# A change to a kernel

A Trainium2 kernel in raw Bass. Each change is traced through the code before it is run; then its result is given, and at the end why.

## The inputs

From the reference program:

~~~python
D_MODEL = 1024
BATCH = 1
SEQ = 512
DEPTH = 2
CHUNK = 64
Q_BLOCK = 128
EPS = 1e-6
MLA_HEADS = 6
MLA_Q_RANK = 256
MLA_KV_RANK = 128
MLA_NOPE = 64
MLA_ROPE = 32
MLA_V = 64
ROPE_THETA = 10000.0
DIFF_HEADS = 6
DIFF_QK = 32
DIFF_V = 2 * DIFF_QK
CH_HEADS = 4
CH_HD = 64
CH_LEFT = 8
CH_BAND = (CH_LEFT + 1) * CHUNK
REL_MAX = 256
N_REL = REL_MAX + CHUNK
MLA_WIDTH = MLA_HEADS * MLA_V
DIFF_WIDTH = DIFF_HEADS * DIFF_V
CH_WIDTH = CH_HEADS * CH_HD
MIX_WIDTH = MLA_WIDTH + DIFF_WIDTH + CH_WIDTH
IN_MLA = MLA_Q_RANK + MLA_KV_RANK + MLA_ROPE
IN_DIFF = 2 * DIFF_HEADS * 2 * DIFF_QK + DIFF_HEADS * DIFF_V
IN_CH = 3 * CH_WIDTH
IN_WIDTH = IN_MLA + IN_DIFF + IN_CH
D_FF = 2816
CONV_W = 3
HEAD_DIM = 64
ROT_DIM = HEAD_DIM // 4
ROPE_THETA_2 = 500000.0
A_Q_HEADS = 8
A_KV_HEADS = 2
A_WINDOW = 128
B_GROUPS = ((128, 1), (512, 4), (2048, 16))
N_B_GROUPS = 3
B_HEADS_PER_GROUP = 4
D_FF_2 = 4 * D_MODEL
PLE_DIM = 256
N_BRANCHES = 2
LN_EPS = 1e-5
B_W = B_HEADS * HEAD_DIM
def setup_inputs(seed=0):
    out = dict(first_inputs(seed))
    for name, value in second_inputs(seed + 1).items():
        if name != "x":
            out[name + "_2"] = value
    return out
def setup_inputs(seed=0):
    import zlib
    import numpy as np
    out = dict(_drawn_inputs(seed))
    spreads = {}
    factors = {'attn_norm': 3.848,
     'mla_q_norm': 8.0,
     'mla_kv_norm': 5.795,
     'diff_norm': 24.944,
     'mla_out_norm': 23.451,
     'chunk_out_norm': 26.044,
     'ffn_norm': 7.211,
     'ffn_conv_b': 6.729,
     'final_norm': 82.061,
     'b_gate_2': 114.825,
     'a_sink_2': 200.0,
     'b_ple_gate_2': 5.865}
    for name, (base, spread) in spreads.items():
        noise = np.random.default_rng([zlib.crc32(name.encode()), seed]).standard_normal(out[name].shape)
        drawn = base * np.exp(spread * noise) if base else spread * noise
        out[name] = __import__('jax').numpy.asarray(drawn.astype(out[name].dtype))
    for name, factor in factors.items():
        out[name] = (out[name] * factor).astype(out[name].dtype)
    return out
~~~

## The kernel

This version passes the check below. Parts that the changes do not touch are left out, as marked.

~~~python
import math
from contextlib import ExitStack
import numpy as np
import concourse.bass as bass
from concourse import mybir
F32 = mybir.dt.float32
F32R = mybir.dt.float32r
I32 = mybir.dt.int32
U8 = mybir.dt.uint8
ALU = mybir.AluOpType
ACT = mybir.ActivationFunctionType
AX = mybir.AxisListType
P = 128
S = 512
NTB = S // P
D = 1024
NC_ = D // P
L = 2
EPS, LN_EPS = 1e-6, 1e-5
NEG = -1e30
UNIT = 1024
RING = 4
MLA_H, MLA_NOPE, MLA_ROPE, MLA_V = 6, 64, 32, 64
MLA_QK = MLA_NOPE + MLA_ROPE
DIFF_H, DIFF_QK, DIFF_V = 6, 32, 64
CH_H, CH_HD, CHUNK, REL_MAX = 4, 64, 64, 256
FF1, FF1_C = 2816, 22
FF1_GROUPS = (8, 8, 6)
A_QH, A_KVH, HD = 8, 2, 64
B_G, B_HG = 3, 4
B_RES = (1, 4, 4)
B_DIL = (1, 4, 16)
FF2_GROUPS = 4
PLE = 256
ALPHA = (2 * L) ** 0.25
UNITS_1 = 4 + 6 + 4 + 6 + 2 + 1 + 8 + 2 * FF1_C + 8 * len(FF1_GROUPS)
UNITS_2 = 17 + 8 + 24 + 8 + 16 * FF2_GROUPS + 10
N_UNITS = L * (UNITS_1 + UNITS_2)
_COLS = [("attn_norm", 8, L), ("ffn_norm", 8, L), ("q_norm", 2, L), ("kv_norm", 1, L), ("mla_out", 3, L),
         ("diff_norm", 3, L), ("ch_out", 2, L), ("conv", 4 * 44, L), ("final", 8, 1), ("lam", 128, L),
         ("b_gate", 16, L), ("b_ple", 8, L), ("ln1_g", 8, L), ("ln1_b", 8, L), ("ln2_g", 8, L), ("ln2_b", 8, L),
         ("sink", 8, L)]
COL = {}
_at = 0
for _n, _w, _l in _COLS:
    for _i in range(_l):
        COL[_n, _i] = _at
        _at += _w
N_ALL = _at
N_COLS = COL["b_gate", 0]
K1 = dict(mask=0, ident=512, halves=640, ones=642, inv=643, sign=644, qs=645)
N_K1 = 648
K2 = dict(wa=0, w0=384, w1=768, w2=896, cos=1024, sin=1536, own=2048, avg=2560, eps=2561, avg0=2563)
N_K2 = 2564
ORDER_1 = ["cq0", "ck0", "cc0", "cc1", "cc2", "dq1", "stats", "dk1", "kr", "sp0", "sp1", "dq2", "dk2", "cq1", "ck1",
           "Q0", "K0", "Q1", "V0", "V1", "Q2", "Q3", "K1", "Q4", "Q5", "K2", "V2", "V3"]
FULL = ["cq0", "ck0", "cc0", "cc1", "cc2", "dq1", "dk1", "kr", "dq2", "dk2", "cq1", "ck1"]
ITEM_AT = {24: "Q0", 25: "K0", 26: "Q1", 27: "V0", 28: "V1", 29: "Q2", 30: "Q3", 31: "K1", 32: "Q4", 33: "Q5", 34: "K2",
           35: "V2", 36: "V3"}
TILES_1 = 4 + len(ORDER_1) + 8 + 2 * FF1_C + 8 * len(FF1_GROUPS)
def tile_1(l, name):
    return l * TILES_1 + 4 + ORDER_1.index(name)
def diff_slope(h):
    return float(np.float32(2.0) ** np.float32(-8.0 * (h + 1) / DIFF_H))
BANK = []
for _n, _ring in ([(4, (0, 1, 2, 3)), (len(ORDER_1), (2, 3)), (8 + 2 * FF1_C + 8 * len(FF1_GROUPS), (2, 3, 0, 1))] * L
                  + [(5, (0, 1, 2, 3)), (12 + 2 * NC_, (2, 3)), (2 * NC_ + 8 + 16 * FF2_GROUPS + 16, (0, 1, 2, 3))] * L):
    BANK += [_ring[_i % len(_ring)] for _i in range(_n)]
USE = [BANK[:_i].count(BANK[_i]) for _i in range(len(BANK))]
class Seq:
    def __init__(self):
        self.unit = self.tile = self.part = self.vgrp = self.chunk = self.val = self.sq = self.norm = 0
        self.s = self.task = self.o = self.x = self.rope = self.kcopy = self.bca = self.bcd = self.mu = 0
        self.sink = self.on = self.chunks = self.root = self.mean = self.back = self.sd = self.var = self.sums = self.aux = self.quarter = self.pair = self.ln = self.sig = 0
    def freed(self, bank):
        return BANK[:self.tile].count(bank)
def pieces(n_tiles, its):
    at = [k * its // (4 * n_tiles) for k in range(4 * n_tiles)]
    return [at.count(it) for it in range(its)], at[3::4]
class Task:
    def __init__(self, maps, n, kind, scale, vs, base, oc, qb, first, last, **more):
        self.maps, self.n, self.kind, self.scale, self.vs = maps, n, kind, scale, vs
        self.base, self.oc, self.qb, self.first, self.last = base, oc, qb, first, last
        self.more = more
def build(nc, xt, weights, cols, k1, k2, relb, pos_row, pos_col, pt, out):
    ctx = ExitStack()
    with ctx:
        sem = lambda n: ctx.enter_context(nc.semaphore(n))
        start = (nc.sbuf_base + 63) // 64 * 64
        size = 229344 - start
        ctx.enter_context(nc.sbuf_tensor("arena", [P, size], U8))
        top = [start]
        def take(nbytes):
            at = top[0]
            top[0] += (nbytes + 31) // 32 * 32
            assert top[0] <= start + size, (top[0], start + size)
            return at
        def place(name, shape, dtype, at):
            return nc.alloc_sbuf_tensor_at(name, shape, dtype, offset=at)
        KB2 = 2048
        x = place("x", [P, NC_, S], F32, take(8 * KB2))
        buf_at = [take(16 * KB2), take(16 * KB2)]
        hi = [place(f"hi{b}", [P, NC_, S], F32R, buf_at[b]) for b in range(2)]
        lo = [place(f"lo{b}", [P, NC_, S], F32R, buf_at[b] + 8 * KB2) for b in range(2)]
        raw = [place(f"w_raw{i}", [P, UNIT], F32, take(4096)) for i in range(RING)]
        whi = [place(f"w_hi{i}", [P, UNIT], F32R, take(4096)) for i in range(RING)]
        wlo = [place(f"w_lo{i}", [P, UNIT], F32R, take(4096)) for i in range(RING)]
        sq = [place(f"sq{i}", [P, S], F32, take(KB2)) for i in range(4)]
        rx = place("rx", [P, S], F32, take(KB2))
        tmp = [place(f"tmp{i}", [P, S], F32, take(KB2)) for i in range(3)]
        col_at = take(4 * N_COLS)
# ... lines 112 to 123 left out
        gate_s += [place(f"gate{i}", [P, S], F32, g2_at + i * KB2) for i in range(3)]
        assert g2_at + 3 * KB2 <= tab_at + 8192 + 5120 + 2 * KB2 and N_COLS >= S and K1["ident"] >= S
        own_at = top[0]
        own = start + size - own_at
        def carve(at, limit):
            pos = [at]
            def f(name, shape, dtype=F32):
                n = (4 * int(np.prod(shape[1:])) + 31) // 32 * 32
                t = place(name, shape, dtype, pos[0])
                pos[0] += n
                assert pos[0] <= limit, (name, pos[0], limit)
                return t
            return f
        O1 = carve(own_at, own_at + own)
        dq = [O1(f"dq{i}", [P, S]) for i in range(3)]
        dk = [O1(f"dk{i}", [P, S]) for i in range(3)]
        vd = O1("vd", [P, NTB, 384])
        vc = O1("vc", [P, NTB, 256])
        cm_at = own_at + 6 * KB2 + 4 * 4 * 640
# ... lines 143 to 160 left out
        EARLY = 25
# ... lines 162 to 185 left out
        ps = ctx.enter_context(nc.psum_tensor("ps", [P, 8, 512], F32))
        S_BANK, TO_BANK, C_BANK = (4, 5, 6), (7, 0, 1), (2, 3, 2, 3, 2, 4, 5, 6)
        MD_BANK, W_BANK, OT_BANK = 4, 5, (6, 7, 0, 1, 4, 6)
# ... lines 189 to 206 left out
        spare = small[0:1, 300:301]
        ident = kc1[:, K1["ident"]:K1["ident"] + P]
        ones = kc1[:, K1["ones"]:K1["ones"] + 1]
        halves = kc1[:, K1["halves"]:K1["halves"] + 2]
        one_avg = kc2[:, K2["avg"]:K2["avg"] + 1]
        avg = one_avg.to_broadcast([P, P])
        avg_first = kc2[:, K2["avg0"]:K2["avg0"] + 1].to_broadcast([P, P])
        eps_of = lambda k: kc2[0:1, K2["eps"] + k:K2["eps"] + k + 1]
        root_row = tmp[2][0:1, :]
        def pcol(name, layer, j):
            c = COL[name, layer] + j
            if c < N_COLS:
                return col[:, c:c + 1]
            c += N_K2 - N_COLS
            return kc2[:, c:c + 1]
# ... lines 222 to 224 left out
        w_used = sem("w_used")
        part_done = sem("part_done")
        d_free = [sem(f"d_free{i}") for i in range(4)]
        v_free = sem("v_free")
# ... lines 229 to 251 left out
        rs_ready = sem("rs_ready")
# ... lines 253 to 261 left out
        act_step = sem("act_step")
        tab_ready = sem("tab_ready")
        tab_act = sem("tab_act")
        rope_done = sem("rope_done")
# ... lines 266 to 287 left out
        def natural_out(l):
            own_square = sq[(NC_ + (2 * NC_ + 3) * l + 3) % 4][:, :].rearrange("p (q c) -> p q c", q=NTB)
            own_query = dq[0][:, :].rearrange("p (q c) -> p q c", q=NTB)
            return ([own_square, vd[:, :, 0:P], vd[:, :, P:2 * P]], [vd[:, :, 2 * P:3 * P], vm[:, :, 0:P], vm[:, :, P:2 * P]],
                    [own_query, vc[:, :, 0:P]])
        def tasks_1(b, l):
            d, c_, m_ = [], [], []
            dn, mn, cn = natural_out(l)
            for h in range(DIFF_H):
                for qb in range(NTB):
# ... lines 298 to 303 left out
                    after = [tile_1(l, f"dq{h // 2}"), tile_1(l, f"dk{h // 2}")] if h in (2, 4) and qb == 0 else []
                    d.append(Task(maps, n, "diff", diff_slope(h), [vd[:, kb, h * 64:h * 64 + 64] for kb in range(qb + 1)],
                                  0, None, qb, False, False, add=dist[:, off:off + n], after=after,
                                  out=dn[h // 2][:, qb, 64 * (h % 2):64 * (h % 2) + 64], ss=4 * h + qb))
# ... lines 308 to 331 left out
        def tasks_2(l):
            ts = []
            for h in range(A_QH):
                for qb in range(NTB):
# ... lines 336 to 339 left out
                    ts.append(Task([(stack[4 + h % 2][:, qb * P:(qb + 1) * P],
                                     stack[2 * kv][:, k0 * P:k1_ * P], stack[2 * kv + 1][:, k0 * P:k1_ * P])], n, "sink", HD ** -0.5, [v2[:, kb, kv * 64:kv * 64 + 64] for kb in range(k0, k1_)],
                                   0, None, qb, False, False, out=ao[h // 2][:, qb, 64 * (h % 2):64 * (h % 2) + 64], at=len(ts) + 1, stacked=48 * l + 5 + h,
                                   add=kc2[:, K2["wa"] + off:K2["wa"] + off + n], sink=pcol("sink", l, h)))
            for g in range(B_G):
                for h in range(B_HG):
                    for qb in range(NTB):
                        k0, k1_ = (max(qb - 1, 0), min(qb + 2, NTB)) if g == 0 else (qb, qb + 1)
                        n = P * (k1_ - k0)
                        off = P if g == 0 and qb == 0 else 0
                        at = K2[f"w{g}"] + off
                        c = 2 * g + h // 2
                        vo = 128 + 256 * g + 64 * h
# ... lines 353 to 359 left out
        def head_2(l, n):
            if n < A_QH:
                return [(aq[n // 2], stack[4 + n % 2], None)], slice(64 * (n % 2), 64 * (n % 2) + 64), L + 17 * l + 5, 48 * l + 5 + n
            m = n - A_QH
            c, p = m // 2, m % 2
            return ([(bq[c], stack[4 + p], None), (bk[c], stack[2 * p], stack[2 * p + 1])], slice(64 * p, 64 * p + 64),
                    L + 17 * l + 5 + 2 * (c + 1), 48 * l + 15 + 3 * m)
        def other(r):
            return slice(64 - r.start, 128 - r.start)
        TASKS = {("1", l): tasks_1(1 - l % 2, l) for l in range(L)}
# ... lines 370 to 378 left out
        def slots_1(l):
            a, b = in_buf[l], 1 - in_buf[l]
            return lambda i: (mk[b][2:6] + mq[b][2:4], mq[b][4:6]) if i < EARLY else (pr[a], pT[a])
        def slots_2(i):
            return pr2, pT2
        QUARTERS = {it: 2 for it in range(24)}
        AHEAD_1 = 1
        QUARTERS.update({0: 2 - AHEAD_1, 14: 4, 15: 0, 16: 0, 17: 4})
        FULL_END = [1, 3, 5, 7, 9, 11, 13, 14, 17, 19, 21, 23]
        CC_END = [FULL_END[FULL.index(f"cc{i}")] for i in range(3)]
        AT_STATS, AT_SPREAD, AT_KR = 12, 15, 20
        AT_FACTOR, AT_SCALE, N_TURN = 44, 46, 5
        SCALE_AT = [AT_SCALE + 2 * k for k in range(N_TURN)]
        AT_PAIR = 64
        N_ROPE, N_GATE, N_CHAIN, N_COMBINE = 12, 10, 3, 3
        FILL_KIND = [("R", "R", "G")[k % 3] for k in range(18)] + ["G"] * 4
        FILL, FILL_END = pieces(N_ROPE + N_GATE, len(TASKS["2", 0]))
# ... lines 396 to 408 left out
            def first_unit(s):
                sp.dma_start(raw[s][:, :], weights[s]).then_inc(w_loaded[s], 16)
            def first_x(c):
                sp.dma_start(x[:, c, :], xt[c * P:(c + 1) * P, :]).then_inc(x_in[c], 16)
# ... lines 413 to 428 left out
        def _(pool):
            def load_high(s, i, first=False):
                if not first:
                    pool.wait_ge(w_used, i * RING + (s + 1 - RING))
                pool.dma_start(whi[s][:, :], weights[i * RING + s]).then_inc(w_hi_in[s], 16)
            def low_half(s, i):
                pool.wait_ge(w_loaded[s], i * 16 + 16)
                pool.wait_ge(w_hi_in[s], i * 16 + 16)
                nc.gpsimd.tensor_tensor(wlo[s][:, :], raw[s][:, :], whi[s][:, :].bitcast(F32),
                                        ALU.subtract).then_inc(w_split, 1)
            for s in range(2):
                load_high(s, 0, True)
            for s in range(2):
                low_half(s, 0)
            for s in range(2, RING):
                load_high(s, 0, True)
            low_half(2, 0)
            with pool.Fori(1, N_UNITS // RING) as i:
# ... lines 447 to 453 left out
        def _(pe):
            q = Seq()
            def product(out_ap, w, xx, first, last, need):
                if need is not None:
                    pe.wait_ge(lo_ready, need)
                nc.tensor.matmul(out_ap, w[0], xx[0], start=first, stop=False)
                nc.tensor.matmul(out_ap, w[1], xx[0], start=False, stop=False)
                return nc.tensor.matmul(out_ap, w[0], xx[1], start=False, stop=last)
            def tile(slot, bank, off, step, m, src, kcs, need, wait_unit=None, wait_free=None):
                if wait_unit is not None:
                    pe.wait_ge(w_split, wait_unit)
                if wait_free is not None:
                    pe.wait_ge(d_free[bank], wait_free)
                for n, kc in enumerate(kcs):
                    w = slice(off + n * step, off + n * step + m)
                    last = product(ps[0:m, bank, :], (whi[slot][:, w], wlo[slot][:, w]),
                                   (src[0][:, kc, :], src[1][:, kc, :]), n == 0, n == len(kcs) - 1,
                                   None if need is None else need + n + 1)
                return last
            def dense(n, src, nk, need=None, lead=0):
                if need is not None and n > 1:
                    def here(j):
                        pe.wait_ge(w_split, q.unit + j + 1)
                        if USE[q.tile + j]:
                            pe.wait_ge(d_free[BANK[q.tile + j]], USE[q.tile + j])
                    def chunk_of(j, kc):
                        pe.wait_ge(lo_ready, need + kc + 1)
                        w, slot = slice(kc * P, (kc + 1) * P), (q.unit + j) % 4
                        last = product(ps[:, BANK[q.tile + j], :], (whi[slot][:, w], wlo[slot][:, w]),
                                       (src[0][:, kc, :], src[1][:, kc, :]), kc == 0, kc == nk - 1, None)
                        if kc == nk - 1:
                            last.then_inc(w_used, 1)
# ... lines 486 to 500 left out
                def four(i, js):
                    for j in js:
                        free = USE[t0 + j]
                        tile((u0 + j) % 4, BANK[t0 + j], 0, P, P, src, kcs, need, i * 4 + (u0 + j + 1),
                             (i + free) if t0 >= 4 else (free if free else None)).then_inc(w_used, 1)
# ... lines 506 to 514 left out
            def spread(bank, src_cols, rows=P):
                for tb in range(NTB):
                    a = src_cols(tb)
                    last = nc.tensor.matmul(ps[:, bank, tb * P:(tb + 1) * P], a, ident, start=True, stop=True)
                return last
            def wide(w):
                return lambda tb: rst[:, tb, w:w + 1].to_broadcast([P, P])
            def sums():
                for tb in range(NTB):
                    last = nc.tensor.matmul(ps[:, 4 + tb, 0:1], rx[:, tb * P:(tb + 1) * P], ones, start=True, stop=True)
                last.then_inc(sum_done, 1)
            def first_sums():
                bank = BANK[q.tile]
                pe.wait_ge(sq_used, q.sq)
                if USE[q.tile]:
                    pe.wait_ge(d_free[bank], USE[q.tile])
                for tb in range(NTB):
                    last = nc.tensor.matmul(ps[:, bank, tb:tb + 1], rx[:, tb * P:(tb + 1) * P], ones, start=True, stop=True)
                last.then_inc(sum_done, 1)
                q.tile += 1
            def first_spread():
                pe.wait_ge(rs_ready, q.norm + 1)
                if USE[q.tile]:
                    pe.wait_ge(d_free[BANK[q.tile]], USE[q.tile])
                spread(BANK[q.tile], wide(0)).then_inc(bc_ready, 1)
                q.tile += 1
                q.norm += 1
            def input_norm():
                if q.bca:
                    pe.wait_ge(r_ready, q.bca)
                q.sq += NC_
                pe.wait_ge(sq_used, q.sq)
                sums()
            def input_spread(copied=1):
                pe.wait_ge(rs_ready, q.norm + 1)
                spread(4, wide(0)).then_inc(bc_ready, 1)
                q.norm += 1
                q.bca += copied
            def all_read():
                for b in range(4):
                    pe.wait_ge(d_free[b], q.freed(b))
                pe.wait_ge(v_free, 4 * q.vgrp)
# ... lines 557 to 580 left out
            def natural(t, kc, tb):
                return t[:, kc, tb * P:(tb + 1) * P]
            def by4(t, kc, tb):
                return t[:, kc, tb:S:4]
            def quarters(n, src):
                for _ in range(n):
                    tile_part(q.unit % 4, BANK[q.tile], src, q.quarter % 4)
                    q.quarter += 1
            def tile_part(slot, bank, src, k):
                if k == 0:
                    pe.wait_ge(w_split, q.unit + 1)
                    pe.wait_ge(d_free[bank], USE[q.tile])
                for kc in (2 * k, 2 * k + 1):
                    w = slice(kc * P, (kc + 1) * P)
                    last = product(ps[:, bank, :], (whi[slot][:, w], wlo[slot][:, w]), (src[0][:, kc, :], src[1][:, kc, :]),
                                   kc == 0, kc == NC_ - 1, None)
                if k == 3:
                    last.then_inc(w_used, 1)
                    q.unit += 1
                    q.tile += 1
            def attention_1(ts, slots, fill):
                n = len(ts)
                on0 = q.on
                for it in range(-1, n + 3):
                    if it + 1 < n:
# ... lines 606 to 610 left out
                        for tile_n in t.more.get("after", ()):
                            pe.wait_ge(d_free[BANK[tile_n]], USE[tile_n] + 1)
                        for lq, rk in t.maps:
                            if q.s >= 3:
                                pe.wait_ge(s_free, q.s - 2)
                            nc.tensor.matmul(ps[:, S_BANK[q.s % 3], 0:t.n], lq, rk, start=True, stop=True).then_inc(s_done, 1)
                            q.s += 1
                    if it >= 0:
# ... lines 619 to 642 left out
            def turn_chunk(src, c, need):
                if c in (0, 1):
                    pe.wait_ge(d_free[C_BANK[c]], q.freed(C_BANK[c]))
                elif c < N_TURN:
                    pe.wait_ge(lo_ready, need + c - 1)
                else:
                    pe.wait_ge(on_ready, q.on)
                q.chunks += 1
                pe.wait_ge(on_scaled, q.chunks)
                for tb in range(NTB):
                    last = nc.tensor.transpose(ps[:, C_BANK[c], tb * P:(tb + 1) * P], src[:, tb, :], ident)
                last.then_inc(chunk_turned, 1)
            def attention(l, ts, slots, fill):
                n = len(ts)
                for it in range(-1, n + 3):
                    if it + 1 < n:
# ... lines 659 to 664 left out
                        s_ap = ps[:, S_BANK[q.s % 3], 0:t.n]
                        nc.tensor.matmul(s_ap, lq, kh, start=True, stop=False)
                        nc.tensor.matmul(s_ap, lq, kl, start=False, stop=True).then_inc(s_done, 1)
                        q.s += 1
                    if it >= 0:
# ... lines 670 to 704 left out
            def keep_busy(n, rows):
                for _ in range(n):
                    nc.tensor.matmul(ps[:, 2, :], ident, rows, start=True, stop=True)
            pe.wait_ge(par_in, 48)
            keep_busy(1, kc1[:, 0:S])
            for l in range(L):
                a, b = in_buf[l], 1 - in_buf[l]
                A, B = (hi[a], lo[a]), (hi[b], lo[b])
# ... lines 713 to 721 left out
                M = (mhi, mlo)
                def item(name):
                    kind, j = name[0], int(name[1])
                    unit = {"Q": j // 3, "K": 2, "V": 2}[kind]
                    slot, bank, free = (q.unit + unit) % 4, BANK[q.tile], USE[q.tile]
                    done = (w_used, 3) if name == "V3" else (part_done, 1)
                    if kind == "Q":
                        tile(slot, bank, j % 3 * P, 3 * P, P, M, [0, 1], mneed,
# ... lines 730 to 732 left out
                    else:
# ... lines 734 to 736 left out
                        product(ps[:, bank, 0:384], (mhi[:, 2, j * P:(j + 1) * P], mlo[:, 2, j * P:(j + 1) * P]),
                                (whi[slot][:, 384:768], wlo[slot][:, 384:768]), True, True, None).then_inc(*done)
                    q.tile += 1
                    if name == "V3":
                        q.unit += 3
                oneed = q.chunk
# ... lines 743 to 745 left out
                def fill(it):
# ... lines 747 to 758 left out
                    elif it == AT_SPREAD:
# ... lines 760 to 765 left out
                        q.tile += 2
                    elif it in ITEM_AT:
                        item(ITEM_AT[it])
                    elif it - 2 in SCALE_AT:
# ... lines 770 to 799 left out
            def embed(pneed, js):
                for j in js:
                    tile(q.unit % 4, BANK[q.tile], j * P, 4 * P, P, (phi, plo), (0, 1), pneed, q.unit + 1,
                         USE[q.tile]).then_inc(w_used if j == 3 else part_done, 1)
                    q.tile += 1
                q.unit += 1 if 3 in js else 0
# ... lines 806 to 826 left out
            pe.wait_ge(sq_ready, q.sq)
            nc.tensor.matmul(ps[0:1, 4, :], one_avg, sq[(q.sq - 1) % 4][:, :], start=False, stop=True).then_inc(sq_used, 1)
            factor_from_row()
            A, B = (hi[0], lo[0]), (hi[1], lo[1])
            M = (ohi, olo)
            def first_mean(t):
                pe.wait_ge(d_free[BANK[t]], USE[t] + 1)
                nc.tensor.matmul(shift_by, avg_first, x[:, 0, :], start=True, stop=True).then_inc(shift_ready, 1)
            def layer_norm(pneed=None):
                q.mu += NC_ - 2
# ... lines 837 to 842 left out
                pe.wait_ge(x_shifted, q.x)
                nc.tensor.matmul(mean_of, avg, x[:, NC_ - 1, :], start=False, stop=True).then_inc(mean_ready, 1)
                pe.wait_ge(sq_ready, q.sq)
                nc.tensor.matmul(ps[0:1, 4, :], one_avg, sq[(q.sq - 1) % 4][:, :], start=False, stop=True).then_inc(sq_used, 1)
                factor_from_row(pneed)
            for l in range(L):
# ... lines 849 to 927 left out
        def _(dve):
            q = Seq()
            V = nc.vector
            step = [0]
            def link(ins):
                step[0] += 1
                ins.then_inc(dve_step, 1)
                dve.wait_ge(dve_step, step[0])
            def tile_ready(last=True):
                if last:
                    dve.wait_ge(w_used, q.unit + 1)
                    q.unit += 1
                else:
                    dve.wait_ge(part_done, q.part + 1)
                    q.part += 1
            def free():
                b = d_free[BANK[q.tile]]
                q.tile += 1
                return b
            def low(src, dst, i):
                dve.wait_ge(hi_ready, q.chunk + 1)
                V.tensor_tensor(dst[1][:, i, :], src, dst[0][:, i, :].bitcast(F32), ALU.subtract).then_inc(lo_ready, 1)
                q.chunk += 1
            def produce(n, val, dst, at=0, where=None):
                where = where or (lambda i, k: tmp[k % 2][:, :])
                v0 = q.val
                for i in range(n + 1):
                    if i < n:
                        if i >= 2:
                            dve.wait_ge(lo_ready, q.chunk)
                        val(i, where(i, v0 + i)).then_inc(val_ready, 1)
                        q.val += 1
                    if i:
                        low(where(i - 1, v0 + i - 1), dst, at + i - 1)
            def add_square(c, n=NC_):
                q.sq += 1
                dve.wait_ge(sq_ready, q.sq)
                to, so_far = (rx[:, :] if n < NC_ - 1 or c == n - 1 else acc), (rx[:, :] if n < NC_ - 1 else acc)
                if c == 1:
                    V.tensor_tensor(to, sq[(q.sq - 2) % 4][:, :], sq[(q.sq - 1) % 4][:, :], ALU.add).then_inc(sq_used, 2)
                elif c > 1:
                    dve.wait_ge(sq_used, q.sq - 1)
                    V.tensor_tensor(to, so_far, sq[(q.sq - 1) % 4][:, :], ALU.add).then_inc(sq_used, 1)
            def add_x(c):
                if 0 < c < NC_ - 1:
                    if c > 1:
                        dve.wait_ge(x_summed, q.mu)
                    V.tensor_tensor(rx[:, :] if c == NC_ - 2 else acc, x[:, 0, :] if c == 1 else acc, x[:, c, :],
                                    ALU.add).then_inc(x_summed, 1)
                    q.mu += 1
            def prep_low(c, gain, dst):
                dve.wait_ge(hi_ready, q.chunk + 1)
                V.scalar_tensor_tensor(out=dst[1][:, c, :], in0=x[:, c, :], scalar=gain(c), in1=dst[0][:, c, :].bitcast(F32),
                                       op0=ALU.mult, op1=ALU.subtract).then_inc(lo_ready, 1)
                q.chunk += 1
# ... lines 983 to 1001 left out
            def scaled(out_ap, bank, rows=slice(0, P)):
                return V.tensor_tensor(out_ap, ps[rows, bank, :], rx[rows, :], ALU.mult)
# ... lines 1004 to 1084 left out
            R = slice(64, 96)
            swap16 = list(range(16, 32)) + list(range(16))
            swap8 = list(range(8, 16)) + list(range(8)) + list(range(16, 32))
            def distances():
                dve.wait_ge(pos_in, 32)
                posf = tmp[0]
                pci = small[:, 292:296]
                link(V.tensor_copy(posf[:, :], cos1[:, :].bitcast(I32)))
                link(V.tensor_copy(pci, small[:, 296:300].bitcast(I32)))
                for qb in range(NTB):
                    off, n = P * (qb * (qb + 1) // 2), P * (qb + 1)
                    V.tensor_scalar(dist[:, off:off + n], posf[:, 0:n], pci[:, qb:qb + 1], None, ALU.subtract).then_inc(tab_ready, 1)
            def distances_masked():
                for qb in range(NTB):
                    off, n = P * (qb * (qb + 1) // 2), P * (qb + 1)
                    dve.wait_ge(tab_act, qb + 1)
                    link(V.tensor_tensor(dist[:, off:off + n], kc1[:, S - n:S], dist[:, off:off + n], ALU.subtract))
            def angles():
# ... lines 1103 to 1106 left out
                MAGIC = 1.5 * 2 ** 23
                inv = kc1[R, K1["inv"]:K1["inv"] + 1]
                link(V.tensor_scalar(ang[R, :], posf[R, :], inv, None, ALU.mult))
                link(V.tensor_scalar(tk[R, :], ang[R, :], 1.0 / (2 * math.pi), MAGIC, ALU.mult, ALU.add))
# ... lines 1111 to 1113 left out
                PI = 3.1415925
# ... lines 1115 to 1117 left out
                link(V.tensor_tensor(ang[R, :], ang[R, :], tk[R, :], ALU.add))
                V.tensor_scalar(cos1[R, :], ang[R, :], PI, -PI, ALU.min, ALU.max).then_inc(tab_ready, 1)
            def signed_sine():
                dve.wait_ge(tab_act, NTB + 2)
                V.memset(cos1[0:64, :], 1.0)
                link(V.tensor_scalar(sin1[R, :], sin1[R, :], kc1[R, K1["sign"]:K1["sign"] + 1], None, ALU.mult))
                link(V.tensor_copy(cos1[96:128, :], sin1[R, :]))
            def rope_96_turn(t):
                if q.rope:
                    dve.wait_ge(rope_done, q.rope)
                q.rope += 1
                link(V.stream_shuffle(tmp[2][R, :], t[R, :], swap16))
                V.tensor_tensor(tmp[2][R, :], tmp[2][R, :], sin1[R, :], ALU.mult).then_inc(rope_turned, 1)
            def rope_96_add(t):
                dve.wait_ge(rope_turned, q.rope)
                link(V.tensor_tensor(t[R, :], t[R, :], cos1[R, :], ALU.mult))
                V.tensor_tensor(t[96:128, :], t[R, :], tmp[2][R, :], ALU.add)
                V.tensor_tensor(t[R, :], t[R, :], tmp[2][R, :], ALU.add).then_inc(rope_done, 1)
            def residual(after=None):
                for c in range(NC_):
                    tile_ready()
                    V.tensor_tensor(x[:, c, :], x[:, c, :], ps[:, BANK[q.tile], :], ALU.add).then_inc(free(), 1)
                    if after:
                        after(c)
            kr = tmp[1]
            for l in range(L):
                a, b = in_buf[l], 1 - in_buf[l]
                A, B = (hi[a], lo[a]), (hi[b], lo[b])
# ... lines 1146 to 1159 left out
                dve.wait_ge(rs_ready, q.norm)
                V.tensor_copy(rstx, rst[:, :, 0]).then_inc(tab_ready, 1)
                li = 0.8 - 0.6 * math.exp(-0.3 * l)
                lp = COL["lam", l]
                lv = col[:, lp:lp + 128].rearrange("p (a d) -> p a d", a=4)
                link(V.tensor_tensor(tmp[2][:, 0:64].rearrange("p (a d) -> p a d", a=2), lv[:, 0:4:2, :], lv[:, 1:4:2, :], ALU.mult))
                V.reduce_sum(lamt[:, 0:2], tmp[2][:, 0:64].rearrange("p (a d) -> p a d", a=2), axis=AX.X).then_inc(tab_ready, 1)
                if l == 0:
                    dve.wait_ge(tab_ready, NTB + 2)
                    angles()
                def query(i, bank):
                    return V.scalar_tensor_tensor(out=dq[i][:, :], in0=ps[:, bank, :], scalar=kc1[:, K1["qs"] + i:K1["qs"] + i + 1],
                                                  in1=rx[:, :], op0=ALU.mult, op1=ALU.mult)
                dve.wait_ge(d_free[BANK[q.tile]], USE[q.tile] + 1)
# ... lines 1174 to 1197 left out
                def side(it):
# ... lines 1199 to 1229 left out
                    elif it == AT_KR:
                        dve.wait_ge(*landed("kr"))
                        rope_96_turn(kr)
                    elif ITEM_AT.get(it - 1, " ")[0] == "Q":
                        name = ITEM_AT[it - 1]
                        dve.wait_ge(part_done, q.part + list(ITEM_AT).index(it - 1) + 1)
                        V.tensor_tensor(mq[b][int(name[1])][:, :], ps[:, bank_of(name), :], cos1[:, :],
                                        ALU.mult).then_inc(freed(name), 1)
# ... lines 1238 to 1258 left out
                def low_turned(c):
                    dve.wait_ge(hi_ready, q.chunk + 1)
                    V.scalar_tensor_tensor(out=A[1][:, c, :], in0=ps[:, C_BANK[c], :], scalar=gains[c],
                                           in1=A[0][:, c, :].bitcast(F32), op0=ALU.mult, op1=ALU.subtract).then_inc(lo_ready, 1)
                    q.chunk += 1
                def scale_heads(t, f):
                    t4 = t.rearrange("p q (h d) -> p q h d", h=2)
                    V.tensor_tensor(t4, t4, f.to_broadcast([P, NTB, 2, 64]), ALU.mult).then_inc(on_scaled, 1)
                def scale_rows(t, f):
                    V.tensor_tensor(t, t, f.to_broadcast([P, NTB, P]), ALU.mult).then_inc(on_scaled, 1)
# ... lines 1269 to 1271 left out
                attention_1(TASKS["1", l], slots_1(l), lamt[:, 4:5], side)
                q.tile = l * TILES_1 + 4 + len(ORDER_1)
                q.unit += 3
                q.part += len(ITEM_AT) - 1
                dve.wait_ge(on_ready, q.on)
                link(V.tensor_tensor(ss[:, 24:48], ss[:, 24:48], rinvs[:, 24:48], ALU.mult))
# ... lines 1278 to 1294 left out
                ff = 0
                for g in FF1_GROUPS:
                    for c in range(g):
                        fc = ff + c
# ... lines 1299 to 1302 left out
                        for k in range(2):
# ... lines 1304 to 1308 left out
                            V.scalar_tensor_tensor(out=cv[k], in0=hb[k][:, 0:S], scalar=cw(0, j), in1=cv[k],
                                                   op0=ALU.mult, op1=ALU.add).then_inc(tab_ready, 1)
                        q.aux += 1
                        dve.wait_ge(act_step, q.aux)
# ... lines 1313 to 1317 left out
                    ff += g
                    if ff < FF1_C:
                        residual()
                    elif l + 1 < L:
# ... lines 1322 to 1324 left out
            def factor_from_row():
                q.sums += 1
                dve.wait_ge(sum_done, q.sums)
                V.reciprocal(rst[:, :, 0], ps[:, 5, 0:4]).then_inc(rs_ready, 1)
                q.norm += 1
                dve.wait_ge(bc_ready, q.norm)
# ... lines 1331 to 1335 left out
            A, B = (hi[0], lo[0]), (hi[1], lo[1])
            cos2, sin2 = kc2[:, K2["cos"]:K2["cos"] + S], kc2[:, K2["sin"]:K2["sin"] + S]
            def shifted(c):
                if c == 0:
# ... lines 1340 to 1359 left out
                def center(c):
                    if c == NC_ - 1:
                        dve.wait_ge(sq_ready, q.sq)
                    V.tensor_tensor(x[:, c, :], x[:, c, :], mean_of, ALU.subtract).then_inc(x_centered, 1)
# ... lines 1364 to 1411 left out
                def stack_low(src, high, low, r, n_high):
                    dve.wait_ge(stack_hi, n_high)
                    to = (low, low) if low is not None else (high,)
                    for dst, rows in zip(to, (other(r), r)):
                        V.tensor_tensor(dst[rows, :], src[r, :], high[r, :].bitcast(F32), ALU.subtract).then_inc(stack_lo, 1)
# ... lines 1417 to 1524 left out
        def _(act):
            q = Seq()
            A_ = nc.scalar.activation
# ... lines 1528 to 1532 left out
            def high(src, dst, i, **kw):
                A_(dst[0][:, i, :], src, ACT.Identity if kw else ACT.Copy, **kw).then_inc(hi_ready, 1)
            def split_high(n, dst, at=0, where=None):
                where = where or (lambda i, k: tmp[k % 2][:, :])
                for i in range(n):
                    q.val += 1
                    act.wait_ge(val_ready, q.val)
                    high(where(i, q.val - 1), dst, at + i)
            def square(src):
                if q.sq >= 4:
                    act.wait_ge(sq_used, q.sq - 3)
                A_(sq[q.sq % 4][:, :], src, ACT.Square).then_inc(sq_ready, 1)
                q.sq += 1
            def x_written(c):
                t = q.tile - NC_ + c
                act.wait_ge(d_free[BANK[t]], USE[t] + 1)
            def prep(gain, dst, ready=True):
                for c in range(NC_):
                    if ready:
                        x_written(c)
                    else:
                        act.wait_ge(x_in[c], 16)
                    A_(dst[0][:, c, :], x[:, c, :], ACT.Copy, scale=gain(c)).then_inc(hi_ready, 1)
                for c in range(NC_):
                    square(x[:, c, :])
            def root(n_cols):
                q.var += 1
                act.wait_ge(var_ready, q.var)
                A_(sdv[:, :, 0:n_cols], var[:, :, 0:n_cols], ACT.Sqrt).then_inc(sd_ready, 1)
            def root_table():
                A_(spare, ident[0:1, 0:1], ACT.Sqrt)
            def row_root(k, row):
                A_(root_row, row, ACT.Sqrt, bias=eps_of(k)).then_inc(row_rooted, 1)
            def tile_ready(last=True):
                if last:
                    act.wait_ge(w_used, q.unit + 1)
                    q.unit += 1
                else:
                    act.wait_ge(part_done, q.part + 1)
                    q.part += 1
            def free():
                b = d_free[BANK[q.tile]]
                q.tile += 1
                return b
            def take_values(dst, n_units, n, at, scale=None):
                q.unit += n_units
                act.wait_ge(w_used, q.unit)
                for tb in range(NTB):
                    kw = {"scale": rstx[:, tb:tb + 1]} if scale else {}
                    A_(dst[:, tb, at:at + n], ps[:, 4 + tb, 0:n], ACT.Copy, **kw).then_inc(v_free, 1)
# ... lines 1583 to 1602 left out
                for it in range(n + 3):
                    if it < n:
                        t, s = ts[it], ts[it].s0
                        act.wait_ge(s_free, s + 1)
                        if t.kind == "sink":
                            q.sink += 1
                            act.wait_ge(ngm_ready, q.sink)
                            A_(esk(s), t.more["sink"], ACT.Exp, bias=ngm(s))
                        p_ap = slots(it)[0][it % 4][:, 0:t.n]
                        A_(p_ap, p_ap, ACT.Exp, bias=t.more.get("m", ngm(s)), scale=-1.0,
                           accum_out=t.more.get("d", rsum(s))).then_inc(exp_done, 1)
                        q.s += 1
                    stacks(it)
                    if 0 <= it - 2 < n:
                        i, t = it - 2, ts[it - 2]
                        act.wait_ge(t_done, t.id + 1)
                        if t.id >= 2:
                            act.wait_ge(pv_done, t.id - 1)
                        A_(slots(i)[1][t.id % 2][:, 0:t.n], ps[:, TO_BANK[i % 3], 0:t.n], ACT.Copy).then_inc(pt_ready, 1)
                    side(it)
            act.wait_ge(par_in, 48)
            prep(lambda c: pcol("attn_norm", 0, c), (hi[0], lo[0]), ready=False)
            act.dma_start(bias[:, 0:2, :], relb[0][:, 0:2, :]).then_inc(aux_in, 16)
            act.dma_start(bias[:, 2:4, :], relb[0][:, 2:4, :]).then_inc(aux_in, 16)
            R = slice(64, 96)
            tabs = 0
            kr = tmp[1]
            for l in range(L):
                a, b = in_buf[l], 1 - in_buf[l]
                A, B = (hi[a], lo[a]), (hi[b], lo[b])
                if l:
                    prep(lambda c: pcol("attn_norm", 1, c), A)
                if l == 0:
                    for qb in range(NTB):
                        off, n = P * (qb * (qb + 1) // 2), P * (qb + 1)
                        tabs += 1
                        act.wait_ge(tab_ready, tabs)
                        A_(dist[:, off:off + n], dist[:, off:off + n], ACT.Abs).then_inc(tab_act, 1)
                q.tile += 2
                act.wait_ge(d_free[BANK[q.tile]], USE[q.tile] + 1)
                A_(sdv[:, :, 0:1], var[:, :, 0:1], ACT.Sqrt).then_inc(sd_ready, 1)
                q.tile += 1
                q.norm += 1
                act.wait_ge(bc_ready, q.norm)
                A_(rx[:, :], ps[:, BANK[q.tile], :], ACT.Copy).then_inc(free(), 1)
                tabs += 2 + (l == 0)
                act.wait_ge(tab_ready, tabs)
                if l == 0:
                    A_(sin1[R, :], sin1[R, :], ACT.Sin).then_inc(tab_act, 1)
                    A_(cos1[R, :], cos1[R, :], ACT.Sin).then_inc(tab_act, 1)
                A_(lamt[:, 2:4], lamt[:, 0:2], ACT.Exp).then_inc(tab_act, 1)
                q.unit += 2
                take_values(vd, 4, 384, 0, True)
                take_values(vc, 2, 256, 0, True)
                mval = [tmp[0], tmp[2], cc[2]]
                bank_of = lambda name: BANK[tile_1(l, name)]
                freed = lambda name: d_free[BANK[tile_1(l, name)]]
                landed = lambda name: (d_free[BANK[tile_1(l, name)]], USE[tile_1(l, name)] + 1)
                gains = ([pcol("diff_norm", l, i) for i in range(3)] + [pcol("ch_out", l, i) for i in range(2)]
                         + [pcol("mla_out", l, i) for i in range(3)])
                def high_turned(c):
                    q.chunks += 1
                    act.wait_ge(chunk_turned, q.chunks)
                    A_(A[0][:, c, :], ps[:, C_BANK[c], :], ACT.Copy, scale=gains[c]).then_inc(hi_ready, 1)
                def side(it):
                    if it - 2 in CC_END:
                        i = CC_END.index(it - 2)
                        act.wait_ge(*landed(f"cc{i}"))
                        square(cc[i][:, :])
                    elif it == AT_STATS + 1:
                        act.wait_ge(*landed("stats"))
                        root(2)
                    elif it == AT_SPREAD + 2:
                        q.bcd += 1
                        act.wait_ge(bc_used, q.bcd)
                        high(mval[0][:, :], (mhi, mlo), 0)
                        for i in (1, 2):
                            act.wait_ge(*landed(f"sp{i - 1}"))
                            high(mval[i][:, :], (mhi, mlo), i)
                        q.norm += 1
                    elif it - 1 in ITEM_AT:
                        name = ITEM_AT[it - 1]
                        kind, j, bank = name[0], int(name[1]), bank_of(name)
                        if name == "V3":
                            act.wait_ge(w_used, q.unit + len(FULL) + 3)
                        else:
                            q.part += 1
                        if kind in "KV" and name != "V3":
                            act.wait_ge(part_done, q.part)
                        if kind == "K":
                            A_(mk[b][2 * j][0:64, :], ps[0:64, bank, :], ACT.Copy)
                            A_(mk[b][2 * j + 1][0:64, :], ps[64:128, bank, :], ACT.Copy).then_inc(freed(name), 1)
                        elif kind == "V":
                            A_(vm[:, j, :], ps[:, bank, 0:384], ACT.Copy).then_inc(freed(name), 1)
                    elif it == AT_FACTOR:
                        q.var += 1
                        act.wait_ge(var_ready, q.var)
                        A_(fac[:, 0:28], fac[:, 0:28], ACT.Sqrt).then_inc(sd_ready, 1)
# ... lines 1701 to 1710 left out
                q.unit += len(FULL) + 3
                q.tile = l * TILES_1 + 4 + len(ORDER_1)
                if l + 1 < L:
                    act.dma_start(bias[:, :, :], relb[l + 1]).then_inc(aux_in, 16)
# ... lines 1715 to 1730 left out
                ff = 0
                for g in FF1_GROUPS:
                    for c in range(g):
                        fc = ff + c
                        for k in range(2):
# ... lines 1736 to 1739 left out
                            A_(cv[k], hb[k][:, 2:S + 2], ACT.Identity, bias=pcol("conv", l, 3 * 44 + j),
                               scale=pcol("conv", l, 2 * 44 + j)).then_inc(act_step, 1)
                        tabs += 2
                        act.wait_ge(tab_ready, tabs)
                        A_(gt[:, :], cv[1], ACT.Silu).then_inc(act_step, 1)
                        split_high(1, A, c, where=lambda i, k: fv[k % 2])
# ... lines 1746 to 1758 left out
            A, B = (hi[0], lo[0]), (hi[1], lo[1])
            def square_shifted(c):
                q.x += 1
                act.wait_ge(x_shifted, q.x)
                square(x[:, c, :])
            def embedded(j):
                tile_ready(last=(j % 4 == 3))
                A_(pes[j][:, :], ps[:, BANK[q.tile], :], ACT.Copy).then_inc(free(), 1)
# ... lines 1767 to 1785 left out
            for l in range(L):
# ... lines 1787 to 1789 left out
                def stack_high(src, high, low, r):
                    for rows in (r, other(r)) if low is not None else (r,):
                        A_(high[rows, :], src[r, :], ACT.Copy).then_inc(stack_hi, 1)
                for kv in range(A_KVH):
                    stack_high(ak, stack[2 * kv], stack[2 * kv + 1], slice(64 * kv, 64 * kv + 64))
                for n in range(2):
                    (part,), r, _, _ = head_2(l, n)
                    stack_high(*part, r)
                take_values(v2, 4, 384, 0)
                take_values(v2, 4, 512, 384)
                def gate(j):
                    tile_ready()
                    A_(gate_s[j][:, :], ps[:, BANK[q.tile], :], ACT.Identity,
                       bias=pcol("b_gate", l, 8 * (j % 2) + j // 2)).then_inc(free(), 1)
                def gates(it):
                    for k, kind in enumerate(FILL_KIND):
                        if FILL_END[k] + 1 == it and kind == "G":
                            gate(FILL_KIND[:k].count("G"))
                        elif FILL_END[k] + 1 == it:
                            q.tile += 1
                            q.unit += 1
                def stacks(it):
                    n = (it + 5) // 4
                    if it % 4 == 3 and n < A_QH + 12:
                        parts, r, ropes, _ = head_2(l, n)
                        act.wait_ge(rope_done, ropes)
                        for src, high, low in parts:
                            A_(high[r, :], src[r, :], ACT.Copy).then_inc(stack_hi, 1)
                    elif it % 4 == 0 and A_QH <= it // 4 + 1 < A_QH + 12:
                        parts, r, _, _ = head_2(l, it // 4 + 1)
                        src, high, _ = parts[1]
                        A_(high[other(r), :], src[r, :], ACT.Copy).then_inc(stack_hi, 1)
                attention(TASKS["2", l], slots_2, stacks, gates)
                def turned_high(c):
                    act.wait_ge(o_turned, 6 * l + c + 1)
                    high(ps[:, OT_BANK[c], :], (ohi, olo), c)
# ... lines 1826 to 1879 left out
def weight_stream(a):
    units = []
    def unit(*parts):
        u = np.zeros((P, UNIT), np.float32)
        at = 0
        for w in parts:
            k = w.shape[0] // P
            v = w.reshape(k, P, w.shape[1]).transpose(1, 0, 2).reshape(P, -1)
            u[:, at:at + v.shape[1]] = v
            at += v.shape[1]
        units.append(u)
    def full(w):
        for c in range(w.shape[1] // P):
            unit(w[:, c * P:(c + 1) * P])
    def wide(w, k):
        for r in range(0, w.shape[0], k * P):
            unit(w[r:r + k * P])
    for l in range(L):
        w = a["w_in"][l]
        def cols_of(at, j):
            unit(w[:, at + j * P:at + (j + 1) * P])
# ... lines 1901 to 1924 left out
        f = 0
        for g in FF1_GROUPS:
            for c in range(f, f + g):
                unit(up[:, c * P:(c + 1) * P])
# ... lines 1929 to 1958 left out
    def put(name, l, v):
        n = v.size // P
        cols[:, COL[name, l]:COL[name, l] + n] = v.reshape(n, P).T
# ... lines 1962 to 1972 left out
def constants():
    p, c = np.arange(P)[:, None], np.arange(S)[None]
    k1 = np.zeros((P, N_K1), np.float32)
    k1[:, 0:S] = np.where((c >= 384 + CHUNK) & (p < CHUNK), NEG, 0.0)
    k1[:, K1["ident"]:K1["ident"] + P] = np.eye(P)
    k1[:64, K1["halves"]] = 1
    k1[64:, K1["halves"] + 1] = 1
    k1[:, K1["ones"]] = 1
    half = MLA_ROPE // 2
    inv = np.float32(10000.0) ** (-np.arange(half, dtype=np.float32) / np.float32(half))
    k1[64:96, K1["inv"]] = np.tile(inv, 2)
    k1[64:80, K1["sign"]] = -1
    k1[80:96, K1["sign"]] = 1
    for h in range(DIFF_H):
        k1[64 * (h % 2):64 * (h % 2) + 64, K1["qs"] + h // 2] = DIFF_QK ** -0.5 / diff_slope(h)
    k2 = np.zeros((P, N_K2), np.float32)
    c3 = np.arange(384)[None] - P
    k2[:, K2["wa"]:K2["wa"] + 384] = np.where(abs(p - c3) > 128, NEG, 0.0)
    k2[:, K2["w0"]:K2["w0"] + 384] = np.where(abs(p - c3) > 64, NEG, 0.0)
    c1 = np.arange(P)[None]
    k2[:, K2["w1"]:K2["w1"] + P] = np.where(abs(p - c1) > 64, NEG, 0.0)
    k2[:, K2["w2"]:K2["w2"] + P] = np.where((p - c1) % (B_DIL[2] // B_RES[2]) != 0, NEG, 0.0)
    inv = np.float32(500000.0) ** (-np.arange(0, 16, 2, dtype=np.float32) / np.float32(16))
    ang = (np.arange(S, dtype=np.float32)[:, None] * inv[None]).astype(np.float32)
    cos, sin = np.cos(ang.astype(np.float64)).T, np.sin(ang.astype(np.float64)).T
    k2[:, K2["cos"]:K2["cos"] + S] = 1
    for b in (0, 64):
        k2[b:b + 16, K2["cos"]:K2["cos"] + S] = np.concatenate([cos, cos])
        k2[b:b + 16, K2["sin"]:K2["sin"] + S] = np.concatenate([sin, -sin])
    k2[:, K2["avg"]] = 1.0 / D
    k2[:, K2["avg0"]] = 1.0 / P
    k2[:, K2["eps"]] = EPS
    k2[:, K2["eps"] + 1] = LN_EPS
    for r in range(B_RES[1]):
        k2[:, K2["own"] + r * P:K2["own"] + (r + 1) * P] = (c1 // 4 == p % 32) & (c1 % 4 == r)
    return k1, k2
def kernel(**inputs):
# ... lines 2010 to 2027 left out
    args = [nc.dram_tensor(n, v.shape, mybir.dt.from_np(v.dtype), kind="ExternalInput").ap() for n, v in arrays.items()]
    args.append(nc.dram_tensor("out", (D, S), F32, kind="ExternalOutput").ap())
# ... lines 2030 to 2033 left out
~~~

## The check

Each version is built for the chip and then run in the instruction-level simulator with its race detector on. The run must end, and the outputs must be finite and agree with the reference within bounds. A version can fail by a data race, a semaphore race, a deadlock, NaN or inf, wrong values, a read of memory that it has not written, or a refusal by the build. The simulator fills memory that was never written with NaN and refuses most reads of bytes that still belong to an earlier tile.

## Change 1, to the kernel above

~~~diff
--- before.py
+++ after.py
@@ -55,15 +55,15 @@
 ORDER_1 = ["cq0", "ck0", "cc0", "cc1", "cc2", "dq1", "stats", "dk1", "kr", "sp0", "sp1", "dq2", "dk2", "cq1", "ck1",
            "Q0", "K0", "Q1", "V0", "V1", "Q2", "Q3", "K1", "Q4", "Q5", "K2", "V2", "V3"]
 FULL = ["cq0", "ck0", "cc0", "cc1", "cc2", "dq1", "dk1", "kr", "dq2", "dk2", "cq1", "ck1"]
-ITEM_AT = {24: "Q0", 25: "K0", 26: "Q1", 27: "V0", 28: "V1", 29: "Q2", 30: "Q3", 31: "K1", 32: "Q4", 33: "Q5", 34: "K2",
-           35: "V2", 36: "V3"}
+ITEM_AT = {24: "Q0", 25: "K0", 26: "Q1", 27: "V0", 28: "V1", 29: "Q2", 30: "Q3", 31: "K1", 33: "Q4", 34: "Q5", 36: "K2",
+           38: "V2", 39: "V3"}
 TILES_1 = 4 + len(ORDER_1) + 8 + 2 * FF1_C + 8 * len(FF1_GROUPS)
 def tile_1(l, name):
     return l * TILES_1 + 4 + ORDER_1.index(name)
 def diff_slope(h):
     return float(np.float32(2.0) ** np.float32(-8.0 * (h + 1) / DIFF_H))
 BANK = []
-for _n, _ring in ([(4, (0, 1, 2, 3)), (len(ORDER_1), (2, 3)), (8 + 2 * FF1_C + 8 * len(FF1_GROUPS), (2, 3, 0, 1))] * L
+for _n, _ring in ([(4, (2, 3, 0, 1)), (len(ORDER_1), (2, 3)), (8 + 2 * FF1_C + 8 * len(FF1_GROUPS), (2, 3, 0, 1))] * L
                   + [(5, (0, 1, 2, 3)), (12 + 2 * NC_, (2, 3)), (2 * NC_ + 8 + 16 * FF2_GROUPS + 16, (0, 1, 2, 3))] * L):
     BANK += [_ring[_i % len(_ring)] for _i in range(_n)]
 USE = [BANK[:_i].count(BANK[_i]) for _i in range(len(BANK))]
@@ -1646,13 +1646,13 @@
                 act.wait_ge(bc_ready, q.norm)
                 A_(rx[:, :], ps[:, BANK[q.tile], :], ACT.Copy).then_inc(free(), 1)
                 tabs += 2 + (l == 0)
+                q.unit += 2
+                take_values(vd, 4, 384, 0, True)
                 act.wait_ge(tab_ready, tabs)
                 if l == 0:
                     A_(sin1[R, :], sin1[R, :], ACT.Sin).then_inc(tab_act, 1)
                     A_(cos1[R, :], cos1[R, :], ACT.Sin).then_inc(tab_act, 1)
                 A_(lamt[:, 2:4], lamt[:, 0:2], ACT.Exp).then_inc(tab_act, 1)
-                q.unit += 2
-                take_values(vd, 4, 384, 0, True)
                 take_values(vc, 2, 256, 0, True)
                 mval = [tmp[0], tmp[2], cc[2]]
                 bank_of = lambda name: BANK[tile_1(l, name)]
~~~

### Trace

1. The diff, hunk by hunk.
 - `ITEM_AT`: Q4 moves 32→33, Q5 33→34, K2 34→36, V2 35→38 and V3 36→39. This touches when `fill` and both `side` functions serve those tiles.
 - `BANK`: the four leading tiles of each first-block layer use banks 2, 3, 0, 1 instead of 0, 1, 2, 3. `USE` and the `d_free` counts follow.
 - ScalarE: `q.unit += 2` and `take_values(vd, 4, 384, 0, True)` move above `act.wait_ge(tab_ready, tabs)`. This touches `vd`, PSUM banks 4 to 7, `rstx`, `w_used`, `v_free`.

2. Does the new `ITEM_AT` lose an item or reorder tiles? It still has 13 keys in the order Q0, K0, Q1, V0, V1, Q2, Q3, K1, Q4, Q5, K2, V2, V3, which matches the tail of `ORDER_1`. VectorE's wait `q.part + list(ITEM_AT).index(it - 1) + 1` goes by index, so Q4 still waits for its ninth item. V3 is served at ScalarE `it` = 40, before `AT_FACTOR` = 44. In the printed tests the new keys do not meet 12, 15, 20 or 44. Parts of `fill`, `side`, `attention_1` and `tasks_1` are left out, so the first use of each late item cannot be fully checked.

3. Do the rotated banks break a count? For layer 0, tiles 0 to 3 are on banks 2, 3, 0, 1 with `USE` 0. Tile 4 (cq0) is on bank 2 with `USE` 1, and tile 5 (ck0) on bank 3 with `USE` 1; the old ring gave the same two counts, though from other tiles. Now cq0 waits for tile 0 to be freed instead of the statistics tile.
 `first_sums` takes tile 2 in bank 0 and `first_spread` tile 3 in bank 1. Both use `BANK[q.tile]`, as does ScalarE's `ps[:, BANK[q.tile], :]`. In layer 0 neither waits, since `USE` is 0.
 `keep_busy` writes bank 2, which tile 0 now takes; both are TensorE matmuls, and the Trainium skill's PSUM page says these writes land in issue order. The last 76 tiles of a layer end on bank 1 (76 is a multiple of 4), and layer 1 starts on bank 2 with counts computed from `BANK`. The printed lines show no fault here.

4. Can the moved `take_values` deadlock? It waits for `w_used` at 2 + 4 = 6 in layer 0: two leading units and four units of `vd`. Meanwhile VectorE can make its three `tab_ready` increments up to `angles()` without ScalarE's sine, whose `tab_act` wait is in `signed_sine`. Nothing printed makes those six units depend on the delayed `Exp` or `Sin`. `values` is left out. No cycle shows.

5. Who writes the operands of the moved read? `take_values` with `scale` true builds `{"scale": rstx[:, tb:tb + 1]}`. So each of its four activations reads a column of `rstx` as a pointer operand. The writer is VectorE: `V.tensor_copy(rstx, rst[:, :, 0]).then_inc(tab_ready, 1)`.
 Layer 0 counts: `distances()` makes `tab_ready` 4, the `rstx` copy makes it 5, `reduce_sum` into `lamt` 6 and `angles()` 7. ScalarE has `tabs` = 4, then `tabs += 2 + 1` gives 7. Its wait for 7 used to precede `take_values`; the only printed `tab_ready` wait before it is now for 4. That wait is met before the `rstx` copy.

6. Does another wait order the copy before the read?
 - `d_free[BANK[q.tile]]` for tile 2 marks that the sums were consumed, upstream of ScalarE's own `Sqrt`; the reciprocal and the copy come later.
 - `bc_ready` comes from `first_spread`, which waited for `rs_ready`. That orders `rst`, but VectorE issues the `rstx` copy only after `dve.wait_ge(rs_ready, q.norm)`. The spread and the copy run side by side, so `bc_ready` says nothing of the copy.
 - `w_used` at 6 is raised by TensorE on finished products. The printed products wait for weights, `lo_ready` and freed banks; none of the printed ones is raised by the `rstx` copy.
 The copy's only increment is `tab_ready`, and no printed path carries it to the moved read. The architecture page of the Trainium skill says engines run in parallel and synchronize only through semaphores.

7. What would the read find? In layer 0 early bytes would be unwritten; in layer 1 they would be layer 0's factors. The copy is tiny and four value units are long, so the data will probably arrive in time. Values would then be right, and the missing order is what the race detector reports. `take_values(vc, ...)` remains after the wait and is covered.

8. Forecast: the bank rotation and item positions show no printed fault. The `rstx` read is unordered in both layers, on every schedule. A data race between VectorE's copy and ScalarE's scale operand should be reported first, ahead of NaN from unwritten bytes. The remaining doubt is an unseen wait inside `values`.

Verdict before the run: it fails with a data race (chance of passing: 8 in 100).

### Result

The version failed with a data race.

~~~text
RaceCondition: Single-core race (core 0)
READ(small_75) without proper synchronization with prior op WRITE(small_75) which is DVE instruction #24, but this READ is only synchronized with DVE instructions through #23.
Prior Instruction I-15561 : DVE TensorCopy wait:S[rs_ready]>=1 out=[dt.float32@small_75_set+288:[[320, 128], [1, 4]]] in=[dt.float32@small_75_set+144:[[320, 128], [8, 4]]]  update:S[tab_ready]++1
Current Instruction I-21811 : ACT Activation wait:S[w_used]>=6 out=[dt.float32@vd_93_set:[[1536, 128], [1, 384]]] in=[dt.float32@ps_set+2048:[[4096, 128], [1, 384]], 0, dt.float32@small_75_set+288:[[320, 128], [1, 1]], 0] func=ActivationFunctionType.Copy  update:S[v_free]++1
~~~

## Trying a fix

Step 5 found it: the message's DVE instruction #24 is the `rstx` copy (+288), whose `tab_ready` increment is layer 0's fifth; ScalarE's first moved `vd` activation reads that column but is ordered only through #23. The repair must wait for this copy in each layer.

~~~diff
--- before.py
+++ after.py
@@ -1648,4 +1648,5 @@
                 tabs += 2 + (l == 0)
                 q.unit += 2
+                act.wait_ge(tab_ready, tabs - 1 - (l == 0))
                 take_values(vd, 4, 384, 0, True)
                 act.wait_ge(tab_ready, tabs)
~~~

The wait is for 7 - 2 = 5 in layer 0 and 53 - 1 = 52 in layer 1, exactly the `rstx` copies. Later `tab_ready` increments come from VectorE in order, and the copy needs no sine or exponential from ScalarE, so no cycle appears. The full wait still guards those. The main doubt is a fault hidden behind this one, in left-out code that serves the moved `ITEM_AT` tiles. Chance of passing: 77 in 100.

The patched version passed the check.

The run confirms that the added wait orders the read in the simulator; the patched version was not run on a chip. It cures the fault: the wait reaches the copy's own increment in each layer. Only the part of the move past that copy is given up; the reads still stand above the sine and exponential. The bank rotation and new `ITEM_AT` passed only together with it. The counts 53 and 52 assume that the left-out lines neither raise `tab_ready` nor change `tabs`; the pass shows that the wait is late enough in both layers.

## Why change 1 failed

The deciding rule is the architecture page's in the Trainium skill: engines synchronize only through semaphores, and unsynced access to the same memory is a real hazard. Before the change, `act.wait_ge(tab_ready, tabs)` stood above the `vd` reads and covered the copy along with the later increments. After the move no wait reached the copy, so a chip could scale `vd` with what `rstx` held before it (not run).

The trace in hindsight. The forecast was right. Steps 5 and 6 decided it, and they hold. Step 7's "probably arrive in time" is a guess about timing that the result does not test on a chip; steps 2 and 4 rested partly on left-out lines of `fill`, `side`, `attention_1` and `values`. The doubt about an unseen ordering wait is settled for layer 0, the only layer that the message shows. The patched version keeps the bank rotation and the new `ITEM_AT`, so those open doubts are settled for the check only.

To carry over. When a read moves above a semaphore wait, list every operand it takes, per-partition scale columns included, and check that a remaining wait orders the read after the operand's own writer, directly or through other semaphores.
